# A change to a kernel

A Trainium2 kernel in raw Bass. Each change is traced through the code before it is run; then its result is given, and at the end why.

## The inputs

From the reference program:

~~~python
D_MODEL = 1024
BATCH = 1
SEQ = 128
DEPTH = 1
DEC_BATCH = 1
DEC_SEQ = 512
PAST_LEN = 128
GRID_W = 64
N_HEADS = 6
HEAD_DIM = 64
V_DIM = 2 * HEAD_DIM
ATTN_QK_WIDTH = N_HEADS * 2 * HEAD_DIM
ATTN_V_WIDTH = N_HEADS * V_DIM
N_FOURIER_GROUPS = 4
FOURIER_GROUP_DIM = 64
FOURIER_WIDTH = N_FOURIER_GROUPS * FOURIER_GROUP_DIM
IN_WIDTH = 2 * ATTN_QK_WIDTH + ATTN_V_WIDTH + FOURIER_WIDTH + 2 * D_MODEL
N_EXPERTS = 16
CAPACITY_FACTOR = 2
D_FF = 2816
ROPE_THETA = 10000.0
Q_BLOCK = 128
EPS = 1e-6
SUBLN_EPS = 1e-5
N_MOD = 6
kernel_name = 'hybrid_diffusion_diffattn_fnet_ec'
_drawn_inputs = setup_inputs
def setup_inputs(seed: int = 0) -> dict:
    key = jax.random.key(seed)
    ks = jax.random.split(key, 32)
    f32 = jnp.float32
    nrm = lambda k, shape, s: jax.random.normal(k, shape, f32) * s
    return {
        'x_prompt': nrm(ks[0], (BATCH, SEQ, D_MODEL), 1.0),
        'x_sample': nrm(ks[1], (DEC_BATCH, DEC_SEQ, D_MODEL), 1.0),
        'c': nrm(ks[2], (DEC_BATCH, D_MODEL), 1.0),
        'cache_k': nrm(ks[3], (DEC_BATCH, DEPTH, N_HEADS, PAST_LEN, 2 * HEAD_DIM), 1.0),
        'cache_v': nrm(ks[4], (DEC_BATCH, DEPTH, N_HEADS, PAST_LEN, V_DIM), 1.0),
        'c_ctx': nrm(ks[5], (D_MODEL,), 1.0),
        'w_mod': nrm(ks[6], (DEPTH, D_MODEL, N_MOD * D_MODEL), 0.5 * D_MODEL ** -0.5),
        'b_mod': nrm(ks[7], (DEPTH, N_MOD * D_MODEL), 0.02),
        'g_pre_mix': 1.0 + nrm(ks[8], (DEPTH, D_MODEL), 0.02),
        'g_post_mix': 1.0 + nrm(ks[9], (DEPTH, D_MODEL), 0.02),
        'g_pre_ffn': 1.0 + nrm(ks[10], (DEPTH, D_MODEL), 0.02),
        'g_post_ffn': 1.0 + nrm(ks[11], (DEPTH, D_MODEL), 0.02),
        'w_in': nrm(ks[12], (DEPTH, D_MODEL, IN_WIDTH), D_MODEL ** -0.5),
        'lam_q1': nrm(ks[13], (DEPTH, HEAD_DIM), 0.1),
        'lam_k1': nrm(ks[14], (DEPTH, HEAD_DIM), 0.1),
        'lam_q2': nrm(ks[15], (DEPTH, HEAD_DIM), 0.1),
        'lam_k2': nrm(ks[16], (DEPTH, HEAD_DIM), 0.1),
        'g_subln': 1.0 + nrm(ks[17], (DEPTH, V_DIM), 0.02),
        'w_proj_attn': nrm(ks[18], (DEPTH, ATTN_V_WIDTH, D_MODEL), ATTN_V_WIDTH ** -0.5),
        'w_proj_fourier': nrm(ks[19], (DEPTH, FOURIER_WIDTH, D_MODEL), FOURIER_WIDTH ** -0.5),
        'w_out': nrm(ks[20], (DEPTH, D_MODEL, D_MODEL), D_MODEL ** -0.5),
        'w_router': nrm(ks[21], (DEPTH, D_MODEL, N_EXPERTS), D_MODEL ** -0.5),
        'w_gate': nrm(ks[22], (DEPTH, N_EXPERTS, D_MODEL, D_FF), D_MODEL ** -0.5),
        'w_up': nrm(ks[23], (DEPTH, N_EXPERTS, D_MODEL, D_FF), D_MODEL ** -0.5),
        'w_down': nrm(ks[24], (DEPTH, N_EXPERTS, D_FF, D_MODEL), D_FF ** -0.5),
    }
def setup_inputs(seed=0):
    import zlib
    import numpy as np
    out = dict(_drawn_inputs(seed))
    spreads = {}
    factors = {'g_post_ffn': 8.0, 'lam_k1': 2.902, 'lam_k2': 2.874, 'g_subln': 3.295}
    for name, (base, spread) in spreads.items():
        noise = np.random.default_rng([zlib.crc32(name.encode()), seed]).standard_normal(out[name].shape)
        drawn = base * np.exp(spread * noise) if base else spread * noise
        out[name] = __import__('jax').numpy.asarray(drawn.astype(out[name].dtype))
    for name, factor in factors.items():
        out[name] = (out[name] * factor).astype(out[name].dtype)
    return out
~~~

## The kernel

This version passes the check below. Parts that the changes do not touch are left out, as marked.

~~~python
from contextlib import ExitStack
import math
import numpy as np
import concourse.bass as bass
from concourse import mybir
F32 = mybir.dt.float32
F32R = mybir.dt.float32r
U32 = mybir.dt.uint32
I32 = mybir.dt.int32
ALU = mybir.AluOpType
ACT = mybir.ActivationFunctionType
AXX = mybir.AxisListType.X
P = 128
D = 1024
KD = D // P
LAT = 512
CTX = 128
TOK = LAT + CTX
NT = TOK // P
NL = LAT // P
H = 6
DH = 64
QKV = H * 2 * DH
HALF = QKV // 2
FW = 256
# ... lines 26 to 35 left out
CT = CL + CC
NMOD = 6
NMB = NMOD * D // 512
# ... lines 39 to 44 left out
NITEM = H * NT
NG = H + 2
SB0 = 16512
def constants():
    tok = np.arange(LAT)
    half = DH // 4
# ... lines 51 to 67 left out
        return np.asarray(v, dtype=np.float32).reshape(-1, P).T
# ... lines 69 to 71 left out
def lam_rows(i):
    lam = np.concatenate([np.asarray(i[n])[0] for n in ("lam_q1", "lam_k1", "lam_q2", "lam_k2")])
    return np.tile(lam, (P, 1))
# ... lines 75 to 87 left out
def down_blocks(w_down):
    pairs = np.asarray(w_down)[0].reshape(E_, NF // 2, 2, P, D).transpose(0, 1, 3, 2, 4)
    return np.ascontiguousarray(pairs).reshape(E_, NF // 2, P, 2 * D)
def projection_blocks(w_in):
# ... lines 92 to 101 stand in the diff
def program(nc, a, o):
    w_mod, w_in, w_out = a["w_mod_blocks"], a["w_in_blocks"], a["w_out"][0]
    w_gu, w_gu_rest, w_dn = a["w_gu"], a["w_gu_rest"], a["w_dn"]
    y_prompt, y_sample, new_k, new_v = o
    with ExitStack() as ctx:
        def at(name, off, shape, dt=F32):
            return nc.alloc_sbuf_tensor_at(name, shape, dt, offset=SB0 + off)
        def sem(name):
            return ctx.enter_context(nc.semaphore(name))
        ps = ctx.enter_context(nc.psum_tensor("ps", [P, 8, 512], F32))
        xn_dram = nc.dram_tensor("xn_dram", [TOK, D], F32)
        ysum_dram = nc.dram_tensor("ysum_dram", [2 * TOK, 512], F32)
        RING = 135168
        E0 = RING + NT * D * 4
# ... lines 116 to 118 left out
        qT = at("qT", 0, [P, H, TOK])
        kT = at("kT", 15360, [P, H, KEYS])
        vr = at("vr", 33792, [P, 6, QKV])
# ... lines 122 to 128 stand in the diff
        Gs = at("Gs", 98304, [P, NT, 2, 256])
# ... lines 130 to 143 stand in the diff
        B0 = 110592
        ggrow = at("ggrow", 33792, [P, 2, D])
        row = [at(f"row{i}", B0 + 8192 + i * 4096, [P, D]) for i in range(2)]
        h2T = [at(f"h2T{i}", B0 + 16384 + i * 4096, [P, KD, P]) for i in range(2)]
        fin = at("fin", 0, [P, NT, D])
# ... lines 149 to 155 stand in the diff
        M0 = E0 + 32768
        mT = at("mT", M0, [P, KD, TOK])
        wo_hi, wo_lo = at("wo_hi", 0, [P, KD, D], F32R), at("wo_lo", E0, [P, KD, D], F32R)
# ... lines 159 to 202 left out
        idx_g = small("idx_g", [CT, 1], I32)
# ... lines 204 to 219 stand in the diff
        mod_done, mod1_ready, mod2_ready = sem("mod_done"), sem("mod1_ready"), sem("mod2_ready")
        h_even, h_odd = sem("h_even"), sem("h_odd")
        z_done, z_act, z_dve = sem("z_done"), sem("z_act"), sem("z_dve")
# ... lines 223 to 225 left out
        s_done, negm_ready, p_ready, a_ready = sem("s_done"), sem("negm_ready"), sem("p_ready"), sem("a_ready")
        aT_done, aT_ev, pv_done, o_taken, ss_done, ss_taken, o_rstd, rT_done, oT_ev = (
            sem(n) for n in ("aT_done", "aT_ev", "pv_done", "o_taken", "ss_done", "ss_taken", "o_rstd", "rT_done", "oT_ev"))
        gate_done, sig_done, pf_ev, pa_done, mg_ev = (
            sem(n) for n in ("gate_done", "sig_done", "pf_ev", "pa_done", "mg_ev"))
# ... lines 231 to 245 left out
            sem(n) for n in ("idxg_set", "idxs_set", "gathered", "scattered"))
# ... lines 247 to 253 stand in the diff
        p_chain = sem("p_chain")
        v_chain = sem("v_chain")
        x_mul, x_add = sem("x_mul"), sem("x_add")
        N_M1 = 4
# ... lines 258 to 270 stand in the diff
        def bank(u):
            return (6, 7, 4, 5)[u] if u < 4 else u % 4
# ... lines 273 to 277 left out
        QK = [u for u, x in enumerate(UNITS) if x[0] in "qk"]
        MOD_AT, MOD_T_AT = {}, {}
        behind, slot = 0, 0
        for kind, i in FLOW[N_M1:]:
            if kind == "in":
                behind, slot = min(u for u, x in enumerate(UNITS) if x[1] == i) + 1, 0
            else:
# ... lines 285 to 290 stand in the diff
        GROUPS = [[(h, NL, h % 3) for h in range(3 * g, 3 * g + 3)] for g in range(2)]
        GROUPS += [[(h, t, t) for t in range(NL)] for h in range(H)]
        items = [x for group in GROUPS for x in group]
        group_end = [sum(len(x) for x in GROUPS[:g + 1]) - 1 for g in range(NG)]
        def parts_of(i):
            return 1 if items[i][1] == NL else 2
# ... lines 297 to 314 stand in the diff
            return t if t == NL else NL - 1 - t
        def cond(t):
            return 1 if t == NL else 0
        def slab_multiplied(eng, kind, i):
            if kind == "in":
                eng.wait_ge(z_done, max(u for u, x in enumerate(UNITS) if x[1] == i) + 1)
            else:
                eng.wait_ge(mrow_done, i + 1)
# ... lines 323 to 347 left out
        def loaded(eng, kind, i):
            if kind == "in":
                eng.wait_ge(ld_slab[i % 2], 16 * (i // 2 + 2))
            elif i < 3:
                eng.wait_ge(ld_slab[i], 16)
            elif i == 3:
                eng.wait_ge(ld_slab_x, 16)
            elif i % 2 == 0:
                eng.wait_ge(ld_slab[2], 16 * ((i - N_M1) // 2 + 2))
            else:
                eng.wait_ge(ld_slab_y, 16 * ((i - N_M1) // 2 + 1))
        block = ctx.enter_context(nc.Block())
        @block.sync
        def _(sp):
            sp.dma_start(par[:, :], a["small"]).then_inc(ld_par, 16)
            for t in TILES:
                src = a["x_prompt"][0] if t == NL else a["x_sample"][0, t * P:(t + 1) * P]
                sp.dma_start(x1[:, home(t), :], src).then_inc(ld_x[t], 16)
            def load_slab(kind, i):
# ... lines 367 to 373 stand in the diff
                    elif i > N_M1 + 1:
                        slab_multiplied(sp, "mod", i - 2)
                    arrived = ld_slab[i] if i < 3 else ld_slab_x if i == 3 else (ld_slab[2], ld_slab_y)[i % 2]
                    sp.dma_start(dst[:, :, :].rearrange("p k n -> p (k n)"), w_mod[i]).then_inc(arrived, 16)
                else:
# ... lines 379 to 383 left out
                    sp.dma_start(dst[:, :, 0:n], w_in[:, c0:c0 + KD * n].rearrange("p (k n) -> p k n", k=KD)).then_inc(
# ... lines 385 to 387 left out
            sp.dma_start(rope[:, :, :, :].rearrange("p t c d -> p t (c d)"), a["rope"]).then_inc(ld_tab, 16)
            sp.dma_start(lamv[:, :], a["lam"]).then_inc(ld_lam, 16)
            for x in FLOW[N_M1:N_M1 + 3]:
# ... lines 391 to 417 stand in the diff
            sp.wait_ge(nv_stored, 16)
# ... lines 419 to 431 left out
                    sp.dma_start(dst[:, 0:1536], w_gu_rest[e, k]).then_inc(w_ld[n % RS], 16)
# ... lines 433 to 439 stand in the diff
                sp.dma_start(dst, fout[:, t, :]).then_inc(out_stored, 16)
# ... lines 441 to 536 left out
        def _(pe):
            def mm(out, lhsT, rhs, first, last, **kw):
                return pe.matmul(out, lhsT, rhs, start=first, stop=last, **kw)
# ... lines 540 to 603 left out
            def transposes(j):
# ... lines 605 to 610 left out
                src = zr[j % 3][:, :]
                for h in range(3):
                    last = pe.transpose(b[:, h * P:(h + 1) * P], src[:, h * P:(h + 1) * P], ident)
                last.then_inc(t_done, 1)
            for u, (kind, n, half, t) in enumerate(UNITS):
# ... lines 616 to 627 stand in the diff
                for i in MOD_T_AT.get(u, ()):
# ... lines 629 to 633 left out
            pe.wait_ge(ld_cache, 32)
            pe.wait_ge(ld_dft, 48)
            wait_unit(pe, 3)
            pe.wait_ge(mod_summed, NMB)
# ... lines 638 to 646 left out
            for c in range(2):
                for i in range(2 * NL):
                    t, part = divmod(i, 2)
# ... lines 650 to 693 left out
            def squares(g, i):
                pe.wait_ge(o_taken, g + 1)
                if 1 <= i:
                    pe.wait_ge(aT_ev, parts_before(min(i - 1, NITEM)))
# ... lines 698 to 700 left out
            def spread(g, i):
                pe.wait_ge(o_rstd, g + 1)
                pe.wait_ge(aT_ev, parts_before(min(i - 1, NITEM)))
                for x in range(len(GROUPS[g])):
# ... lines 705 to 727 stand in the diff
                    scores(i)
# ... lines 729 to 746 left out
                if 1 <= i <= NITEM and parts_of(i - 1) == 2:
                    turn(i - 1, 1)
# ... lines 749 to 767 stand in the diff
                                                GG1[:, c, k:k + 1].to_broadcast([P, P]), ident)
                    last.then_inc(gg_done, 1)
            def out_proj(i, part):
# ... lines 771 to 775 left out
                if i == 0 and part == 0:
                    pe.wait_ge(mg_ev, KD)
                for n in range(2):
                    for k in range(KD):
# ... lines 780 to 785 left out
                        hi, lo = mT_hi[:, k, t * P:(t + 1) * P], mT_lo[:, k, t * P:(t + 1) * P]
# ... lines 787 to 878 left out
            def inner(G, c, g):
                if G < 2:
                    x, half = divmod(c, 2)
# ... lines 882 to 929 left out
        def _(act):
# ... lines 931 to 937 left out
            def mod_copy(i):
# ... lines 939 to 942 left out
                act.activation(mrow[:, :], ps[:, 6 + i % 2, :], ACT.Copy).then_inc(mrow_ready, 1)
# ... lines 944 to 946 left out
            for k in range(1, KD, 2):
                act.wait_ge(xT_lat, k + 1)
                act.activation(hT[:, k, 0:LAT], ps[:, k % 4, :], ACT.Identity, bias=modT[:, SH1 + k, 0:1],
                               scale=A1[:, 0, k:k + 1]).then_inc(h_odd, 1)
            act.wait_ge(xT_ctx, 1)
            for k in range(4, KD):
# ... lines 953 to 958 stand in the diff
                act.wait_ge(t_done, j + 1)
                b = ps[:, 4 + j % 2, 0:HALF].rearrange("p (h t) -> p h t", h=3)
                kind, _, half, t = UNITS[QK[j]]
                h0 = 3 * half
                if kind == "q":
                    act.activation(qT[:, h0:h0 + 3, t * P:(t + 1) * P], b, ACT.Copy, scale=DH ** -0.5).then_inc(t_ev, 1)
                else:
                    act.activation(kT[:, h0:h0 + 3, P + t * P:2 * P + t * P], b, ACT.Copy).then_inc(t_ev, 1)
            for u, (kind, n, half, t) in enumerate(UNITS):
                if kind == "f" or kind == "v" or t == NL:
                    act.wait_ge(z_done, u + 1)
                if kind == "f":
                    c0, c1 = (0, LAT) if t < NL else (LAT, TOK)
                    act.activation(fT[:, half, c0:c1], ps[:, bank(u), 0:c1 - c0], ACT.Copy).then_inc(z_act, 1)
                elif kind == "v":
                    act.activation(vr[:, t + 1, half * HALF:(half + 1) * HALF], ps[:, bank(u), 0:HALF],
                                   ACT.Copy).then_inc(z_act, 1)
                elif t == NL:
# ... lines 977 to 979 left out
                    act.activation(zr[j % 3][:, :], ps[:, bank(u), 0:HALF], ACT.Copy).then_inc(z_act, 1)
                if u - 1 in QK:
# ... lines 982 to 987 stand in the diff
            for c in range(2):
                act.wait_ge(fm_done, c + 3)
                act.activation(fmT[:, c, LAT:TOK], ps[:, 2 + c, 0:CTX], ACT.Copy).then_inc(fm_ev, 1)
# ... lines 991 to 1001 left out
            def turned(i, part):
# ... lines 1003 to 1005 left out
                if g >= 1 and x == 0:
                    act.wait_ge(pv_done, g)
                j0, n = (0, 1) if parts_of(i) == 1 else ((0, 3), (3, 2))[part]
                act.activation(aT[:, j0:j0 + n, x * P:(x + 1) * P], ps[:, 4, 0:n * P].rearrange("p (j q) -> p j q", j=n),
                               ACT.Copy).then_inc(aT_ev, 1)
            def o_take(g):
                act.wait_ge(pv_done, g + 1)
                if g >= 1:
                    act.wait_ge(ss_done, g)
                    act.wait_ge(oT_ev, g)
# ... lines 1016 to 1054 stand in the diff
                act.activation(wo_hi[:, k, :], wo_sb[:, k, :], ACT.Copy).then_inc(wo_hi_ready, 1)
            for m in range(KD):
# ... lines 1057 to 1109 left out
            def result_out(e):
# ... lines 1111 to 1113 left out
                act.activation(yrB[0:64, :], ps[0:64, 4, :], ACT.Copy,
                               scale=gB[:, bass.ds(number(e), 1)]).then_inc(yb_low, 1)
# ... lines 1116 to 1132 left out
            act.wait_ge(gg2_done, 1)
            for b in range(4):
# ... lines 1135 to 1141 stand in the diff
            steps = [0]
            def link(ins):
# ... lines 1144 to 1146 left out
            for t in TILES:
                dve.wait_ge(x_rs, TILES.index(t) + 1)
                dve.tensor_scalar(xn[:, t, :], x1[:, home(t), :], rsx[:, t:t + 1], None, ALU.mult).then_inc(xn_ready, 1)
# ... lines 1150 to 1175 left out
            last.then_inc(h_even, 1)
            dve.wait_ge(ld_par, 16)
            dve.tensor_scalar(gsub[:, :], pT[:, 96:97], 1.0 - LAM_INIT, None, ALU.mult)
            dve.wait_ge(ld_lam, 16)
            for i in range(2):
                dve.tensor_tensor_reduce(zt[:, DH * i:DH * (i + 1)], lamv[:, 2 * i * DH:(2 * i + 1) * DH],
                                         lamv[:, (2 * i + 1) * DH:(2 * i + 2) * DH], 1.0, 0.0,
# ... lines 1183 to 1188 stand in the diff
                dve.wait_ge(z_done, u + 1)
                if j >= 3:
# ... lines 1191 to 1207 left out
                dve.tensor_tensor(z[:, :], z[:, :], zt[:, :], ALU.add).then_inc(z_dve, 1)
            for u, (kind, n, half, t) in enumerate(UNITS):
                if u in QK and t < NL:
# ... lines 1211 to 1216 stand in the diff
            for c in range(2):
                dve.scalar_tensor_tensor(GG1[:, c, :], modT[:, GT1:GT1 + KD, c], 0.5, pT[:, G_POST_MIX:G_POST_MIX + KD],
# ... lines 1219 to 1222 left out
            for t in range(NT):
                for c in range(2):
# ... lines 1225 to 1230 stand in the diff
                for c in range(2):
                    n = 2 * i + c
# ... lines 1233 to 1244 left out
            def mean_square(g):
                n = len(GROUPS[g])
                dve.wait_ge(ss_done, g + 1)
                dve.tensor_scalar(o_rs[:, g, 0:n], ps[:, 4, 0:n], 1.0 / (2 * DH), SUB_EPS, ALU.mult,
                                  ALU.add).then_inc(ss_taken, 1)
            def normed(g):
# ... lines 1251 to 1253 left out
                if t == NL:
                    out = oT[:, h:h + n, LAT:TOK]
                    dve.scalar_tensor_tensor(out, o_sb[:, 0:n * P].rearrange("p (j q) -> p j q", j=n), gsub[:, 0:1],
                                             ps[:, 4, 0:n * P].rearrange("p (j q) -> p j q", j=n), ALU.mult,
                                             ALU.mult).then_inc(oT_ev, 1)
# ... lines 1259 to 1273 stand in the diff
                if i - 3 in group_end:
# ... lines 1275 to 1288 stand in the diff
            def out_low(k):
# ... lines 1290 to 1299 stand in the diff
                link(dve.scalar_tensor_tensor(t_pa[:, LAT:TOK], gate[:, LAT:TOK], 1.0, ps[:, 2 + m % 2, 0:P], ALU.add,
                                              ALU.mult))
                dve.tensor_tensor(mT[:, m, :], mT[:, m, :], t_pa[:, :], ALU.add).then_inc(mg_ev, 1)
# ... lines 1303 to 1396 left out
            def tokens_scaled(e):
                dve.wait_ge(xeT_done, val(e, 1, 1))
                for c, (c0, c1) in enumerate(((0, CL), (CL, CT))):
                    src = ps[:, 6:8, 0:4 * CT].rearrange("p b (k c) -> p b k c", k=4)[:, :, :, c0:c1]
# ... lines 1401 to 1415 left out
            def turned_second(e, G):
# ... lines 1417 to 1420 left out
                for half in range(2):
                    p0 = 64 * half
                    src = ps[p0:p0 + 64, 6, 0:3 * P].rearrange("p (g y h t) -> p g y h t", g=3, y=2, h=2)[:, :, :, half, :]
# ... lines 1424 to 1455 left out
            for t in range(NT):
# ... lines 1457 to 1459 left out
                dve.tensor_tensor(fout[:, t, :], fout[:, t, :], x1[:, home(t), :], ALU.add).then_inc(f_ready, 1)
_INS = ["x_prompt", "x_sample", "c", "cache_k", "cache_v", "c_ctx", "w_mod", "b_mod", "g_pre_mix", "g_post_mix",
# ... lines 1462 to 1464 left out
def kernel(**inputs):
    import concourse.bacc as _bacc
# ... lines 1467 to 1475 stand in the diff
    given["ck"] = cached_keys(inputs["cache_k"])
    given["cv"] = cached_values(inputs["cache_v"])
# ... lines 1478 to 1481 left out
    given = {n: np.ascontiguousarray(v, dtype=np.float32) for n, v in given.items()}
# ... lines 1483 to 1489 left out
~~~

## The check

Each version is built for the chip and then run in the instruction-level simulator with its race detector on. The run must end, and the outputs must be finite and agree with the reference within bounds. A version can fail by a data race, a semaphore race, a deadlock, NaN or inf, wrong values, a read of memory that it has not written, or a refusal by the build. The simulator fills memory that was never written with NaN and refuses most reads of bytes that still belong to an earlier tile. The race detector takes semaphore waits and drains, with what follows from them, as order. Queue order serves between TensorE's matmuls and transposes, except in the row-tile case below; on another engine it does not order a compute instruction's write after an earlier compute instruction's read, whatever the distance. It also counts as data races, when nothing orders them, two engines on one PSUM bank and 32-partition quadrant, reads included; two matmuls from different row tiles of one tiling mode into one bank and quadrant; and two Pool instructions in which different Q7 cores both read or both write the same 16 partitions, the cores being counted from each operand's start partition. A wait on an engine's compute instruction covers its earlier compute instructions. Most reads of SBUF or PSUM bytes last written under another tensor's name are refused, padding included.

## Change 1, to the kernel above

~~~diff
--- before.py
+++ after.py
@@ -92,10 +92,12 @@
     w = np.asarray(w_in)[0].reshape(KD, P, -1)
     cols = [(3 * QKV, FW)] + [(i * HALF, HALF) for i in (2, 3, 0, 1, 4, 5)]
     return np.concatenate([w[:, :, c:c + n].transpose(1, 0, 2).reshape(P, KD * n) for c, n in cols], 1)
-def gate_blocks(w_in, w_fourier):
-    w = np.asarray(w_in)[0][:, 3 * QKV + FW:].reshape(KD, P, 2, KD, P).transpose(3, 1, 2, 0, 4).reshape(KD, P, 2 * KD * P)
-    f = np.asarray(w_fourier)[0].reshape(2, P, KD, P).transpose(2, 1, 0, 3).reshape(KD, P, 2 * P)
-    return np.concatenate([w, f], 2)
+def gate_blocks(w_in):
+    return np.asarray(w_in)[0][:, 3 * QKV + FW:].reshape(KD, P, 2, KD, P).transpose(3, 2, 1, 0, 4).reshape(KD, 2, P, KD * P)
+def fourier_blocks(w_fourier):
+    return np.asarray(w_fourier)[0].reshape(2, P, KD, P).transpose(2, 1, 0, 3).reshape(KD, P, 2 * P)
+def attention_blocks(w_attn):
+    return np.asarray(w_attn)[0].reshape(H, P, KD, P).transpose(2, 1, 0, 3).reshape(KD, P, H * P)
 def modulation_blocks(w_mod):
     blocks = np.asarray(w_mod)[0].reshape(KD, P, NMB, 512).transpose(2, 1, 0, 3)
     return np.ascontiguousarray(blocks).reshape(NMB, P, KD * 512)
@@ -122,7 +124,8 @@
         xn = at("xn", 52224, [P, NT, D])
         oT = at("oT", 52224, [P, H, TOK])
         fmT = at("fmT", 67584, [P, 2, TOK])
-        hT = at("hT", 72704, [P, KD, TOK])
+        hT, hT_lo = at("hT", 72704, [P, KD, TOK]), at("hT_lo", 72704, [P, KD, TOK], F32R)
+        hT_hi = at("hT_hi", RING, [P, KD, TOK], F32R)
         mrow1 = [at(f"mrow1_{i}", 46080 + i * 2048, [P, 512]) for i in range(2)]
         mrow2 = [at(f"mrow2_{i}", 52224 + i * 2048, [P, 512]) for i in range(2)]
         fT = at("fT", 93184, [P, 2, TOK])
@@ -130,14 +133,17 @@
         dftl = at("dftl", 108544, [P, NL, 2, LAT])
         dftc = at("dftc", 124928, [P, 2, CTX])
         chan = at("chan", 125952, [P, 256])
-        w_pa = at("w_pa", 93184, [P, H, D])
+        w_pa = [at(f"w_pa{m}", 15360 + m * 3072 if m < H else 41984 + (m - H) * 3072, [P, H, P]) for m in range(KD)]
         rope = at("rope", 126976, [P, NL, 2, DH])
         zr = [at(f"zr{i}", 129024 + i * 1536, [P, HALF]) for i in range(3)]
         zt = at("zt", 133632, [P, HALF])
-        gw = [at(f"gw{i}", E0 + i * 9216, [P, 18, P]) for i in range(2)]
-        aT = at("aT", E0 + 18432, [P, 5, LAT])
-        t_f = at("t_f", E0 + 28672, [P, TOK])
-        t_a = at("t_a", RING, [P, KD, TOK])
+        aT = at("aT", E0, [P, 5, LAT])
+        w_pf = [at(f"w_pf{i}", E0 + 10240 + i * 1024, [P, 2, P]) for i in range(2)]
+        gq = [at(f"gq{i}", E0 + 12288 + i * 4096, [P, KD, P]) for i in range(3)]
+        gq_lo = [at(f"gq_lo{i}", E0 + 12288 + i * 4096, [P, KD, P], F32R) for i in range(3)]
+        gq_hi = [at(f"gq_hi{i}", o_, [P, KD, P], F32R) for i, o_ in enumerate((E0 + 24576, E0 + 28672, E0 + 48128, 0))]
+        t_f = at("t_f", 113664, [P, TOK])
+        t_a = at("t_a", 93184, [P, KD, TOK])
         o_sb, o_sq = at("o_sb", 117760, [P, LAT]), at("o_sq", 119808, [P, LAT])
         t_pa = at("t_pa", 117760, [P, TOK])
         o_rs = at("o_rs", 124416, [P, NG, 4])
@@ -149,7 +155,11 @@
         fout = at("fout", 20480, [P, NT, D])
         ggrow2 = at("ggrow2", 40960, [P, 2, D])
         slab = [at(f"slab{i}", E0 + i * 16384, [P, KD, 512]) for i in range(3)]
-        slab_x, slab_y = at("slab_x", 0, [P, KD, 512]), at("slab_y", 56320, [P, KD, 512])
+        slab_x = at("slab_x", 0, [P, KD, 512])
+        slab_y = [at(f"slab_y{i}", o_, [P, KD, 512]) for i, o_ in enumerate((33792, 56320))]
+        in_slab = [at(f"in_slab{i}", E0 + i * 12288, [P, KD, HALF]) for i in range(2)]
+        in_lo = [at(f"in_lo{i}", E0 + i * 12288, [P, KD, HALF], F32R) for i in range(2)]
+        in_hi = [at(f"in_hi{i}", E0 + 24576 + i * 12288, [P, KD, HALF], F32R) for i in range(2)]
         lamv = at("lamv", E0 + 49152, [P, 4 * DH])
         sil_w = at("sil_w", E0 + 50176, [P, KD, 32])
         wo_sb = at("wo_sb", E0, [P, KD, D])
@@ -204,16 +214,20 @@
         assert SB0 + S0[0] <= 229344, S0[0]
         G_PRE_MIX, G_POST_MIX, G_PRE_FFN, G_POST_FFN, C_COL = 48, 56, 64, 72, 80
         SH1, SC1, GT1, SH2, SC2, GT2 = (KD * i for i in range(NMOD))
-        ld_par, ld_lam, ld_tab, ld_cache, ld_dft, ld_wr, ld_wp, ld_wo = (
-            sem(n) for n in ("ld_par", "ld_lam", "ld_tab", "ld_cache", "ld_dft", "ld_wr", "ld_wp", "ld_wo"))
+        ld_par, ld_lam, ld_tab, ld_cache, ld_dft, ld_wr, ld_wo = (
+            sem(n) for n in ("ld_par", "ld_lam", "ld_tab", "ld_cache", "ld_dft", "ld_wr", "ld_wo"))
         ld_x = [sem(f"ld_x{t}") for t in range(NT)]
         ld_slab = [sem(f"ld_slab{i}") for i in range(3)]
         ld_slab_x = sem("ld_slab_x")
         ld_slab_y = sem("ld_slab_y")
-        ld_gw = [sem(f"ld_gw{i}") for i in range(2)]
+        ld_gq = [sem(f"ld_gq{i}") for i in range(3)]
+        ld_wf = [sem(f"ld_wf{i}") for i in range(2)]
+        ld_wa = [sem(f"ld_wa{i}") for i in range(2)]
+        hh_ready, hl_ready, in_hi_ready, in_lo_ready, gq_hi_ready, gq_lo_ready = (
+            sem(n) for n in ("hh_ready", "hl_ready", "in_hi_ready", "in_lo_ready", "gq_hi_ready", "gq_lo_ready"))
         silu_ready = sem("silu_ready")
         x_sq, xn_ready = sem("x_sq"), sem("xn_ready")
-        lam_sum, lam_exp, lam_ready = sem("lam_sum"), sem("lam_exp"), sem("lam_ready")
+        lam_sum, lam_exp = sem("lam_sum"), sem("lam_exp")
         zero_set = sem("zero_set")
         xT_lat, xT_ctx = sem("xT_lat"), sem("xT_ctx")
         sil_zero, mrow_done, mrow_ready, mod_summed = (sem(n) for n in ("sil_zero", "mrow_done", "mrow_ready", "mod_summed"))
@@ -247,7 +261,6 @@
         pool_turn = sem("pool_turn")
         xeT_done, sil_ready, hid_ready, hidT_done, yr_ready = (
             sem(n) for n in ("xeT_done", "sil_ready", "hid_ready", "hidT_done", "yr_ready"))
-        ld_fin = [sem(f"ld_fin{t}") for t in range(NT)]
         gg2_done, gg2_ev, f_sq, f_ready, out_stored = (
             sem(n) for n in ("gg2_done", "gg2_ev", "f_sq", "f_ready", "out_stored"))
         x_rs, y_rs, x1_rs, f_rs = (sem(n) for n in ("x_rs", "y_rs", "x1_rs", "f_rs"))
@@ -258,13 +271,13 @@
         INP = [FW] + 6 * [HALF]
         FLOW = [("mod", i) for i in range(N_M1)]
         left = list(range(N_M1, NMB))
-        for n, many in enumerate((0, 2, 2, 1, 1, 1, 1)):
+        for n, many in enumerate((0, 2, 2, 2, 2, 0, 0)):
             FLOW += [("in", n)] + [("mod", left.pop(0)) for _ in range(many)]
         assert not left
         def slab_of(kind, i):
             if kind == "in":
-                return slab[i % 2]
-            return slab[i] if i < 3 else slab_x if i == 3 else (slab[2], slab_y)[i % 2]
+                return in_slab[i % 2]
+            return slab[i] if i < 3 else slab_x if i == 3 else slab_y[i % 2]
         UNITS = [("f", 0, c, t) for t in (0, NL) for c in range(2)]
         for n, kind in enumerate("kkqqvv"):
             UNITS += [(kind, 1 + n, n % 2, t) for t in range(NT)]
@@ -285,6 +298,13 @@
                 MOD_AT[behind + slot] = [i]
                 MOD_T_AT[behind + slot + 1] = [i]
                 slot += 2
+        SPLIT_AT = {}
+        for n in range(2, 7):
+            u0 = min(u for u, x in enumerate(UNITS) if x[1] == n - 1)
+            for u, piece in ((u0 + 2, 0), (u0 + 3, 1), (u0 + 3, 2), (u0 + 4, 3)):
+                SPLIT_AT.setdefault(u, []).append((n, piece))
+        def last_unit(n):
+            return max(u for u, x in enumerate(UNITS) if x[1] == n) + 1
         def wait_unit(eng, u):
             who, n = ev_of[u]
             eng.wait_ge(z_act if who == "a" else z_dve, n)
@@ -297,18 +317,26 @@
         def parts_before(i):
             return sum(parts_of(x) for x in range(i))
         SLOTS = NITEM + 4
-        PIECES = [(m, j, k) for m in range(KD) for j, n in enumerate((10, 10, 3)) for k in range(n)]
-        share = [(3, 3, 0) if i < 6 else (2, 2, 1) if i < NITEM else (7, 0, 0) for i in range(SLOTS)]
+        HT = TOK // 2
+        PIECES = [(m, j, x, k) for m in range(KD) for j, n in enumerate((KD, KD, 2)) for x in range(2) for k in range(n)]
+        share = [(6, 6, 0) if i < 6 else (3, 3, 2) if i < NITEM else (6, 0, 0) for i in range(SLOTS)]
         first_piece = [sum(sum(x) for x in share[:i]) for i in range(SLOTS + 1)]
         assert first_piece[-1] == len(PIECES)
         def pieces(i, part):
             n = first_piece[i] + sum(share[i][:part])
             return range(n, n + share[i][part])
-        def groups_done(i, part):
-            return [3 * PIECES[n][0] + PIECES[n][1] for n in pieces(i, part) if PIECES[n][2] == (9, 9, 2)[PIECES[n][1]]]
-        def gate_taken(eng, g):
-            m, j = divmod(g, 3)
-            eng.wait_ge(*((sig_done, 2 * m + j + 1) if j < 2 else (pf_ev, m + 1)))
+        def halves_done(i, part):
+            return [6 * m + 2 * j + x for m, j, x, k in (PIECES[n] for n in pieces(i, part)) if k == (KD, KD, 2)[j] - 1]
+        def splits(i):
+            return [2 * m + j + 2 for m, j, x, k in (PIECES[n] for part in range(3) for n in pieces(i, part))
+                    if j < 2 and x == 1 and k == 0 and 2 * m + j + 2 < 2 * KD]
+        def group_gone(s):
+            return 6 * (s // 2) + 2 * (s % 2) + 2
+        def high_place(s):
+            return s % 3 if s % 3 < 2 else 2 if s < 14 else 3
+        def half_taken(eng, n):
+            m, r = divmod(n, 6)
+            eng.wait_ge(*((sig_done, 4 * m + r + 1) if r < 4 else (pf_ev, 2 * m + r - 3)))
         TILES = [NL] + list(range(NL))
         LATE = list(range(NL)) + [NL]
         def home(t):
@@ -367,7 +395,7 @@
                 dst = slab_of(kind, i)
                 if kind == "mod":
                     if i == N_M1:
-                        slab_multiplied(sp, "mod", 2)
+                        sp.wait_ge(mod_done, N_M1)
                     elif i == N_M1 + 1:
                         sp.wait_ge(xT_lat, KD)
                         sp.wait_ge(xT_ctx, 1)
@@ -391,27 +419,40 @@
                 load_slab(*x)
             slab_multiplied(sp, "mod", N_M1 - 1)
             sp.dma_start(kT[:, :, 0:P], a["ck"]).then_inc(ld_cache, 16)
-            sp.dma_start(vr[:, 0, :], a["cv"]).then_inc(ld_cache, 16)
             sp.dma_start(w_r[:, :, :].rearrange("p k e -> p (k e)"), a["w_r"]).then_inc(ld_wr, 16)
             sp.dma_start(dftl[:, :, :, :], a["dftl"].rearrange("(t p) c n -> p t c n", p=P)).then_inc(ld_dft, 16)
             sp.dma_start(dftc[:, :, :], a["dftc"]).then_inc(ld_dft, 16)
             sp.dma_start(chan[:, :], a["chan"]).then_inc(ld_dft, 16)
             for x in FLOW[N_M1 + 3:]:
                 load_slab(*x)
+            slab_multiplied(sp, "mod", NMB - 2)
+            sp.dma_start(vr[:, 0, :], a["cv"]).then_inc(ld_cache, 16)
+            def attention_weights(m):
+                if m < H:
+                    sp.wait_ge(s_done, 2 * 3 + NL * (m + 1))
+                else:
+                    sp.wait_ge(pv_done, NG)
+                sp.dma_start(w_pa[m][:, :, :].rearrange("p h n -> p (h n)"), a["w_pa"][m]).then_inc(ld_wa[m // H], 16)
+            sp.wait_ge(z_done, last_unit(5))
             for m in range(KD):
+                for j in range(2):
+                    s = 2 * m + j
+                    if s >= 3:
+                        sp.wait_ge(gate_done, group_gone(s - 3))
+                    sp.dma_start(gq[s % 3][:, :, :].rearrange("p k n -> p (k n)"), a["w_gates"][m, j]).then_inc(ld_gq[s % 3], 16)
                 if m < 2:
                     sp.wait_ge(z_done, len(UNITS))
                 else:
-                    sp.wait_ge(gate_done, 3 * (m - 1))
-                if m == 2:
-                    sp.dma_start(w_pa[:, :, :], a["w_proj_attn"][0].rearrange("(h p) n -> p h n", p=P)).then_inc(ld_wp, 16)
-                sp.dma_start(gw[m % 2][:, :, :].rearrange("p k n -> p (k n)"), a["w_gates"][m]).then_inc(ld_gw[m % 2], 16)
-            sp.wait_ge(gate_done, 3 * KD)
-            sp.wait_ge(pf_ev, KD)
+                    sp.wait_ge(gate_done, 6 * (m - 1))
+                sp.dma_start(w_pf[m % 2][:, :, :].rearrange("p k n -> p (k n)"), a["w_pf"][m]).then_inc(ld_wf[m % 2], 16)
+                if m >= 4:
+                    attention_weights(m - 4)
+            for m in range(4, KD):
+                attention_weights(m)
+            sp.wait_ge(gate_done, 6 * KD)
             sp.wait_ge(oT_ev, NG)
             sp.dma_start(wo_sb[:, :, :], w_out.rearrange("(k p) n -> p k n", p=P)).then_inc(ld_wo, 16)
-            for t, m in ((NL, 1), (0, 3), (1, 4), (2, 6), (3, 7)):
-                sp.wait_ge(mg_ev, m + 1)
+            for t in LATE:
                 src = a["x_prompt"][0] if t == NL else a["x_sample"][0, t * P:(t + 1) * P]
                 sp.dma_start(x1[:, home(t), :], src).then_inc(ld_x[t], 16)
             sp.wait_ge(nk_stored, 32)
@@ -433,7 +474,7 @@
             sp.wait_ge(scattered, 16 * NT + 48 * E_)
             for t in range(NT):
                 src = ysum_dram[2 * t * P:2 * (t + 1) * P, :].rearrange("(p n) d -> p (n d)", n=2)
-                sp.dma_start(fin[:, t, :], src).then_inc(ld_fin[t], 16)
+                sp.dma_start(fin[:, t, :], src).then_inc(ld_x[t], 16)
             for t in range(NT):
                 sp.wait_ge(f_ready, t + 1)
                 dst = y_prompt[0] if t == NL else y_sample[0, t * P:(t + 1) * P]
@@ -616,12 +657,16 @@
                 if u < 4:
                     continue
                 if UNITS[u - 1][1] != n:
-                    loaded(pe, "in", n)
+                    pe.wait_ge(in_lo_ready, 4 * n)
                 if u >= 8:
                     wait_unit(pe, u - 4)
+                if n == 1:
+                    pe.wait_ge(hl_ready, t + 1)
                 for k in range(KD):
-                    last = mm(ps[:, bank(u), 0:HALF], hT[:, k, t * P:(t + 1) * P], slab_of("in", n)[:, k, 0:HALF],
-                              k == 0, k == KD - 1)
+                    hi, lo = hT_hi[:, k, t * P:(t + 1) * P], hT_lo[:, k, t * P:(t + 1) * P]
+                    mm(ps[:, bank(u), 0:HALF], hi, in_hi[n % 2][:, k, :], k == 0, False)
+                    mm(ps[:, bank(u), 0:HALF], lo, in_hi[n % 2][:, k, :], False, False)
+                    last = mm(ps[:, bank(u), 0:HALF], hi, in_lo[n % 2][:, k, :], False, k == KD - 1)
                 last.then_inc(z_done, 1)
                 if u - 1 in QK:
                     transposes(QK.index(u - 1))
@@ -705,23 +750,23 @@
                     last = pe.transpose(ps[:, 4, x * P:(x + 1) * P], o_rs[:, g, x:x + 1].to_broadcast([P, P]), ident)
                 last.then_inc(rT_done, 1)
             def gate_piece(n):
-                m, j, x = PIECES[n]
-                g = 3 * m + j
-                many = (KD, KD, 2)[j]
-                rhs = hT if j < 2 else fmT
-                lhs = gw[m % 2][:, (0, KD, 2 * KD)[j]:(KD, 2 * KD, 2 * KD + 2)[j], :]
-                if x == 0 and j == 0:
-                    pe.wait_ge(ld_gw[m % 2], 16 * (m // 2 + 1))
-                if x == 0 and g >= 2:
-                    gate_taken(pe, g - 2)
-                if x == many and g >= 1:
-                    gate_taken(pe, g - 1)
-                if x < many:
-                    mm(ps[:, 5 + g % 2, :], lhs[:, x, :], rhs[:, x, 0:LAT], x == 0, x == many - 1)
-                    return
-                for k in range(4 * (x - many), min(4 * (x - many) + 4, many)):
-                    last = mm(ps[:, 7, (g % 2) * P:(g % 2 + 1) * P], lhs[:, k, :], rhs[:, k, LAT:TOK], k == 0, k == many - 1)
-                if k == many - 1:
+                m, j, x, k = PIECES[n]
+                half, s = 6 * m + 2 * j + x, 2 * m + j
+                if k == 0 and half >= 3:
+                    half_taken(pe, half - 3)
+                out, tok = ps[:, 5 + half % 3, 0:HT], slice(x * HT, (x + 1) * HT)
+                if j == 2:
+                    if k == 0 and x == 0:
+                        pe.wait_ge(ld_wf[m % 2], 16 * (m // 2 + 1))
+                    last = mm(out, w_pf[m % 2][:, k, :], fmT[:, k, tok], k == 0, k == 1)
+                else:
+                    if k == 0 and x == 0:
+                        pe.wait_ge(gq_lo_ready, s + 1)
+                    high, low = gq_hi[high_place(s)][:, k, :], gq_lo[s % 3][:, k, :]
+                    mm(out, high, hT_hi[:, k, tok], k == 0, False)
+                    mm(out, high, hT_lo[:, k, tok], False, False)
+                    last = mm(out, low, hT_hi[:, k, tok], False, k == KD - 1)
+                if k == (KD, KD, 2)[j] - 1:
                     last.then_inc(gate_done, 1)
             for i in range(SLOTS):
                 if i < NITEM:
@@ -749,19 +794,19 @@
                 for n in pieces(i, 2):
                     gate_piece(n)
             pe.wait_ge(oT_ev, NG)
-            pe.wait_ge(ld_wp, 16)
             pe.wait_ge(p_ready, 2 * NITEM)
             for m in range(KD):
                 if m >= 2:
                     pe.wait_ge(mg_ev, m - 1)
+                pe.wait_ge(ld_wa[m // H], 16 * H if m < H else 16 * (KD - H))
                 for k in range(H):
-                    mm(ps[:, m % 2, :], w_pa[:, k, m * P:(m + 1) * P], oT[:, k, 0:LAT], k == 0, k == H - 1)
+                    mm(ps[:, m % 2, :], w_pa[m][:, k, :], oT[:, k, 0:LAT], k == 0, k == H - 1)
                 for k in range(H):
-                    last = mm(ps[:, 2 + m % 2, 0:P], w_pa[:, k, m * P:(m + 1) * P], oT[:, k, LAT:TOK], k == 0, k == H - 1)
+                    last = mm(ps[:, 2 + m % 2, 0:P], w_pa[m][:, k, :], oT[:, k, LAT:TOK], k == 0, k == H - 1)
                 last.then_inc(pa_done, 1)
                 if m == 0:
-                    gate_taken(pe, 3 * KD - 1)
-                    gate_taken(pe, 3 * KD - 2)
+                    for n in range(6 * KD - 3, 6 * KD):
+                        half_taken(pe, n)
                     for c in range(2):
                         for k in range(KD):
                             last = pe.transpose(ps[:, 4 + 2 * c + k // 4, (k % 4) * P:(k % 4 + 1) * P],
@@ -953,6 +998,24 @@
                 last = act.activation(hT[:, k, LAT:TOK], ps[:, 4 + k // 4, (k % 4) * P:(k % 4 + 1) * P], ACT.Identity,
                                       bias=modT[:, SH1 + k, 1:2], scale=A1[:, 1, k:k + 1])
             last.then_inc(h_odd, 1)
+            def in_high(n, piece):
+                if piece == 0:
+                    loaded(act, "in", n)
+                    act.wait_ge(mrow_done, 3)
+                    if n >= 3:
+                        act.wait_ge(z_done, last_unit(n - 2))
+                k = 2 * piece
+                act.activation(in_hi[n % 2][:, k:k + 2, :], in_slab[n % 2][:, k:k + 2, :], ACT.Copy).then_inc(in_hi_ready, 1)
+            act.wait_ge(h_even, KD // 2)
+            act.wait_ge(h_odd, KD // 2)
+            for t in range(NT):
+                if t == NL:
+                    act.wait_ge(h_even, KD // 2 + 1)
+                    act.wait_ge(h_odd, KD // 2 + 1)
+                act.activation(hT_hi[:, :, t * P:(t + 1) * P], hT[:, :, t * P:(t + 1) * P], ACT.Copy).then_inc(hh_ready, 1)
+                if t == 0:
+                    for piece in range(4):
+                        in_high(1, piece)
             act.wait_ge(lam_sum, 2)
             act.activation(lexp[:, :], lsum[:, :], ACT.Exp).then_inc(lam_exp, 1)
             def t_copy(j):
@@ -982,6 +1045,18 @@
                     t_copy(QK.index(u - 1))
                 for i in MOD_AT.get(u, ()):
                     mod_copy(i)
+                for x in SPLIT_AT.get(u, ()):
+                    in_high(*x)
+            def gate_high(s):
+                act.wait_ge(ld_gq[s % 3], 16 * (s // 3 + 1))
+                act.wait_ge(z_done, len(UNITS))
+                if s >= 3:
+                    act.wait_ge(gate_done, group_gone(s - 3))
+                if high_place(s) == 3:
+                    act.wait_ge(s_done, 2 * 3 + 2 * NL)
+                act.activation(gq_hi[high_place(s)][:, :, :], gq[s % 3][:, :, :], ACT.Copy).then_inc(gq_hi_ready, 1)
+            for s in range(2):
+                gate_high(s)
             for c in range(2):
                 act.wait_ge(fm_done, c + 1)
                 act.activation(fmT[:, c, 0:LAT], ps[:, c, :], ACT.Copy).then_inc(fm_ev, 1)
@@ -1016,39 +1091,40 @@
                 w = len(GROUPS[g]) * P
                 act.activation(o_sq[:, 0:w], ps[:, 4, 0:w], ACT.Square)
                 act.activation(o_sb[:, 0:w], ps[:, 4, 0:w], ACT.Copy).then_inc(o_taken, 1)
-            def half_tanh(g):
-                m, j = divmod(g, 3)
-                if j == 2:
+            def half_tanh(n):
+                m, r = divmod(n, 6)
+                if r >= 4:
                     return
-                act.wait_ge(gate_done, g + 1)
-                if j == 1 and m >= 1:
-                    act.wait_ge(pf_ev, m)
-                buf = t_a[:, KD - 1 - m, :] if j == 0 else t_f[:, :]
-                act.activation(buf[:, 0:LAT], ps[:, 5 + g % 2, :], ACT.Tanh, scale=0.5)
-                act.activation(buf[:, LAT:TOK], ps[:, 7, (g % 2) * P:(g % 2 + 1) * P], ACT.Tanh,
-                               scale=0.5).then_inc(sig_done, 1)
+                x = r % 2
+                act.wait_ge(gate_done, n + 1)
+                if r >= 2 and m >= 1:
+                    act.wait_ge(pf_ev, 2 * m - 1 + x)
+                buf = t_a[:, m, :] if r < 2 else t_f[:, :]
+                act.activation(buf[:, x * HT:(x + 1) * HT], ps[:, 5 + n % 3, 0:HT], ACT.Tanh, scale=0.5).then_inc(sig_done, 1)
             for i in range(SLOTS):
                 if i < NITEM:
                     exps(i)
                 if i - 2 in group_end:
                     o_take(group_end.index(i - 2))
-                for g in groups_done(i, 0):
-                    half_tanh(g)
+                for n in halves_done(i, 0):
+                    half_tanh(n)
                 if 1 <= i <= NITEM:
                     turned(i - 1, 0)
-                for g in groups_done(i, 1):
-                    half_tanh(g)
+                for n in halves_done(i, 1):
+                    half_tanh(n)
                 if 1 <= i <= NITEM and parts_of(i - 1) == 2:
                     turned(i - 1, 1)
-                for g in groups_done(i, 2):
-                    half_tanh(g)
+                for n in halves_done(i, 2):
+                    half_tanh(n)
+                for s in splits(i):
+                    gate_high(s)
             act.wait_ge(gg_done, 1)
             act.wait_ge(pv_done, NG)
             for b in range(4):
                 act.activation(ggrow[:, b // 2, (b % 2) * 512:(b % 2 + 1) * 512], ps[:, 4 + b, :], ACT.Copy).then_inc(gg_ev, 1)
             def merged_high(m):
                 act.wait_ge(mg_ev, m + 1)
-                act.wait_ge(gate_done, 3 * KD)
+                act.wait_ge(gate_done, 6 * KD)
                 act.activation(mT_hi[:, m, :], mT[:, m, :], ACT.Copy).then_inc(m_hi, 1)
             def out_high(k):
                 act.wait_ge(ld_wo, 16)
@@ -1135,7 +1211,7 @@
                 act.activation(ggrow2[:, b // 2, (b % 2) * 512:(b % 2 + 1) * 512], ps[:, (0, 1, 2, 7)[b], :],
                                ACT.Copy).then_inc(gg2_ev, 1)
             for t in range(NT):
-                act.wait_ge(ld_fin[t], 16)
+                act.wait_ge(ld_x[t], 48)
                 act.activation(fout[:, t, :], fin[:, t, :], ACT.Square, accum_out=ssx[:, t:t + 1]).then_inc(f_sq, 1)
         @block.vector
         def _(dve):
@@ -1183,6 +1259,19 @@
                                          ALU.mult, ALU.add, lsum[:, i:i + 1]).then_inc(lam_sum, 1)
             dve.wait_ge(lam_exp, 1)
             dve.tensor_scalar(nlam[:, :], lexp[:, 1:2], lexp[:, 0:1], LAM_INIT, ALU.subtract, ALU.subtract)
+            def in_low(n, piece):
+                dve.wait_ge(in_hi_ready, 4 * (n - 1) + piece + 1)
+                k = 2 * piece
+                dve.tensor_tensor(in_lo[n % 2][:, k:k + 2, :], in_slab[n % 2][:, k:k + 2, :],
+                                  in_hi[n % 2][:, k:k + 2, :].bitcast(F32), ALU.subtract).then_inc(in_lo_ready, 1)
+            for piece in range(4):
+                in_low(1, piece)
+            for t in range(NT):
+                dve.wait_ge(hh_ready, t + 1)
+                dve.wait_ge(z_done, 2 if t < NL else 4)
+                cols = slice(t * P, (t + 1) * P)
+                dve.tensor_tensor(hT_lo[:, :, cols], hT[:, :, cols], hT_hi[:, :, cols].bitcast(F32),
+                                  ALU.subtract).then_inc(hl_ready, 1)
             dve.wait_ge(ld_tab, 16)
             def rotate(j, u):
                 kind, n, half, t = UNITS[u]
@@ -1211,6 +1300,12 @@
                     rotate(QK.index(u), u)
                 for i in MOD_T_AT.get(u, ()):
                     mod_sum(i)
+                for x in SPLIT_AT.get(u, ()):
+                    in_low(*x)
+            def gate_low(s):
+                dve.wait_ge(gq_hi_ready, s + 1)
+                dve.tensor_tensor(gq_lo[s % 3][:, :, :], gq[s % 3][:, :, :],
+                                  gq_hi[high_place(s)][:, :, :].bitcast(F32), ALU.subtract).then_inc(gq_lo_ready, 1)
             dve.wait_ge(mod_summed, NMB)
             link(mod_bias(2 * KD, NMOD * KD))
             gain(A2, SC2, G_PRE_FFN, 1.0)
@@ -1225,6 +1320,8 @@
                     dve.wait_ge(g_done, g + 1)
                     dve.tensor_copy(Gs[:, t, c, :], ps[:, 4 + g % 3, 0:256]).then_inc(g_ev, 1)
                     g += 1
+            for s in range(2):
+                gate_low(s)
             def maxima(i):
                 w = CTX if items[i][1] == NL else P + LAT
                 dve.wait_ge(s_done, i + 1)
@@ -1259,15 +1356,16 @@
                 else:
                     dve.scalar_tensor_tensor(oT[:, h, 0:LAT], o_sb[:, :], gsub[:, 0:1], ps[:, 4, :], ALU.mult,
                                              ALU.mult).then_inc(oT_ev, 1)
-            def fourier_gated(g):
-                m, j = divmod(g, 3)
-                if j < 2:
+            def fourier_gated(n):
+                m, r = divmod(n, 6)
+                if r < 4:
                     return
-                dve.wait_ge(sig_done, 2 * m + 2)
-                dve.wait_ge(gate_done, g + 1)
-                dve.scalar_tensor_tensor(mT[:, m, 0:LAT], t_f[:, 0:LAT], 1.0, ps[:, 5 + g % 2, :], ALU.add, ALU.mult)
-                dve.scalar_tensor_tensor(mT[:, m, LAT:TOK], t_f[:, LAT:TOK], 1.0, ps[:, 7, (g % 2) * P:(g % 2 + 1) * P],
-                                         ALU.add, ALU.mult).then_inc(pf_ev, 1)
+                x = r - 4
+                tok = slice(x * HT, (x + 1) * HT)
+                dve.wait_ge(sig_done, 4 * m + 3 + x)
+                dve.wait_ge(gate_done, n + 1)
+                dve.scalar_tensor_tensor(mT[:, m, tok], t_f[:, tok], 1.0, ps[:, 5 + n % 3, 0:HT], ALU.add,
+                                         ALU.mult).then_inc(pf_ev, 1)
             for i in range(SLOTS):
                 if i < NITEM:
                     maxima(i)
@@ -1275,14 +1373,16 @@
                     mean_square(group_end.index(i - 3))
                 if i - 4 in group_end:
                     normed(group_end.index(i - 4))
-                for g in groups_done(i, 0):
-                    fourier_gated(g)
+                for n in halves_done(i, 0):
+                    fourier_gated(n)
                 if i < NITEM:
                     combine(i)
-                for g in groups_done(i, 1):
-                    fourier_gated(g)
-                for g in groups_done(i, 2):
-                    fourier_gated(g)
+                for n in halves_done(i, 1):
+                    fourier_gated(n)
+                for n in halves_done(i, 2):
+                    fourier_gated(n)
+                for s in splits(i):
+                    gate_low(s)
             def merged_low(m):
                 dve.wait_ge(m_hi, m + 1)
                 dve.tensor_tensor(mT_lo[:, m, :], mT[:, m, :], mT_hi[:, m, :].bitcast(F32), ALU.subtract).then_inc(m_lo, 1)
@@ -1290,10 +1390,10 @@
                 dve.wait_ge(wo_hi_ready, k + 1)
                 dve.tensor_tensor(wo_lo[:, k, :], wo_sb[:, k, :], wo_hi[:, k, :].bitcast(F32),
                                   ALU.subtract).then_inc(wo_lo_ready, 1)
-            dve.wait_ge(sig_done, 2 * KD)
+            dve.wait_ge(sig_done, 4 * KD)
             for m in range(KD):
                 dve.wait_ge(pa_done, m + 1)
-                gate = t_a[:, KD - 1 - m, :]
+                gate = t_a[:, m, :]
                 if m >= 1:
                     dve.wait_ge(mg_ev, m)
                 dve.scalar_tensor_tensor(t_pa[:, 0:LAT], gate[:, 0:LAT], 1.0, ps[:, m % 2, :], ALU.add, ALU.mult)
@@ -1467,9 +1567,11 @@
     from concourse.bass_utils import run_bass_kernel_spmd as _run
     nc = _bacc.Bacc("TRN2", target_bir_lowering=False, num_devices=1)
     arrays, aps = {}, {}
-    given = {n: np.ascontiguousarray(inputs[n]) for n in _INS if n in ("x_prompt", "x_sample", "w_proj_attn", "w_out")}
+    given = {n: np.ascontiguousarray(inputs[n]) for n in _INS if n in ("x_prompt", "x_sample", "w_out")}
     given["w_in_blocks"] = projection_blocks(inputs["w_in"])
-    given["w_gates"] = gate_blocks(inputs["w_in"], inputs["w_proj_fourier"])
+    given["w_gates"] = gate_blocks(inputs["w_in"])
+    given["w_pf"] = fourier_blocks(inputs["w_proj_fourier"])
+    given["w_pa"] = attention_blocks(inputs["w_proj_attn"])
     given["small"] = small_columns(inputs)
     given["lam"] = lam_rows(inputs)
     given["w_r"] = router_blocks(inputs["w_router"])
~~~

### Trace

**Step 1, the hunks.**
- Host code: gates are split per (m, j), with separate `w_pf` and `w_pa` arrays.
- Layout: `hT_lo` in place on `hT`, `hT_hi` at RING. `w_pa[m]` goes over kT/vr, and `t_a` and `t_f` go over fT/Gs/dftl. `aT`, `w_pf`, `gq`, three of the four `gq_hi`, `in_slab`, `in_hi` sit in E0, and `slab_y` becomes a pair.
- Semaphores: `ld_wp`, `lam_ready`, `ld_gw`, `ld_fin` go. `ld_gq`, `ld_wf`, `ld_wa` and six split counters come.
- Flow: modulation blocks 4..11 follow projections 1..4. `SPLIT_AT` is new.
- Gates: 288 pieces, halves of 320 columns, banks 5..7.
- sync, PE, ACT and DVE streams follow this; the final load counts on `ld_x`.

**Step 2, host layouts.** `transpose(3, 2, 1, 0, 4)` on (k, p, j, m, n) gives (m, j, p, k, n), so `[m, j]` is [128, 1024] and matches `gq`. The attention array becomes (m, p, h, n), and `w_pa[m][:, k, :]` is head k, output block m. Both agree with the matmuls.

**Step 3, projection slabs.** E0 = 135168 + 20480 = 155648. Relative to E0: in_slab 0..24576, in_hi[0] 24576..36864, in_hi[1] 36864..49152. The old slabs 0..2 cover 0..49152. Can `in_high(1, 0)` overwrite a live slab 2? `act.wait_ge(mrow_done, 3)` closes it, since block 4 and later even blocks now use `slab_y[0]`. For n = 3, `z_done` at `last_unit(1)` = 9 frees in_hi[1]. For n = 6 it is last_unit(4) = 24. The DVE's reads of the high part reach z_done through `in_lo_ready`. The wait before the first two projection loads is in left-out lines.

**Step 4, in-place lows.** DVE writes `in_lo` over `in_slab` after `in_hi_ready` 4(n-1)+piece+1: 1 for the first, 24 for the last. ACT has read each piece by then. PE waits `4 * n`. For `hT_lo`, the f32 reads of hT by units 0,1 (latent) and 2,3 (context) must be over: `z_done` 2 or 4 is waited, and `hh_ready` covers ACT. Unit 4 + t waits `hl_ready` t + 1. Each operand is produced as F32R, and the DVE reads the high part through `bitcast(F32)`.

**Step 5, hT_hi at RING.** It covers 135168..155648, where the tokens' first copy may lie. ACT has passed `xT_lat` 8 and `xT_ctx` 1, so the xn path from x1 is finished. Its counters: h_even and h_odd reach 4 + 1 each, as waited. The x1 reload follows `gate_done` 48, the last reader of hT_hi.

**Step 6, does the split loop lock?** Units of projection n start at 4 + 5(n-1). Projection 2 is split at u = 6, 7, 7, 8, and PE needs 8 low pieces at u = 9. Projection 3 is split at u = 11; sync first loads blocks 6 and 7, which need blocks 4 and 5 multiplied, at u = 5 and 7. Projection 4 is split at 16 and needs block 7, multiplied at 12. Projection 6 is split at u = 26 and waits for unit 23 and its load. ACT does `t_copy` and `mod_copy` before the split of the same u, and DVE rotates first, so PE at u is never held by it.

**Step 7, slab_y[0] at 33792..50176.** It covers mrow1 (46080..50176) and vr row 0. The first load waits `mod_done` 4; that increment is in left-out lines, as is the choice between mrow1 and mrow2. The cached values now load after `slab_multiplied(sp, "mod", NMB - 2)`, block 10, the last in this slab. The v units start at u = 24; blocks 10 and 11 are multiplied at u = 20 and 22. Slab_y[1] keeps its xT waits.

**Step 8, gate buffers.** aT 0..10240, w_pf ..12288, gq 12288..24576, high 0 and 1 ..32768. gq covers in_slab[1], last used by n = 5: sync waits `last_unit(5)`. w_pf and the high places wait all 34 units. High place 2 is 48128..52224, which is mT rows 6 and 7 (32768 + 6·2560 = 48128). Is it live when row 6 is written? Its last group is s = 11 (m = 5). `fourier_gated(40)` waits gate_done 41, long past it, and s = 14 goes to place 3. Place 3 is bytes 0..4096, inside heads 0 and 1 of qT; `s_done` 14 = 6 + 8 closes that.

**Step 9, the loads.** Load s waits group s-3: s = 3 waits 2, s = 15 waits group_gone(12) = 38. `gate_high` repeats it. w_pf[m%2] waits 6(m-1), all of m-2. The group of s = 2 is split in slot 0 (piece 8) and used at piece 36, slot 3. s = 14 is split at piece 224, slot 25, and used at 252, slot 28. Sync's `attention_weights(2)` waits s_done 18 ahead of that load, met around slot 17. No cycle.

**Step 10, piece counts and banks.** 8·36 = 288 = 6·12 + 24·8 + 4·6. Half n starts after half n-3 is taken: r = 3 gives sig_done 4m+4, r = 5 gives pf_ev 2m+2, both right. The tightest wait is r = 0 on the previous r = 3, five pieces apart. r = 3 ends at 31, 67, 103, 139 and the next starts at 36, 72, 108, 144, always in a later slot. The tanh writes t_f after pf_ev 2m-1+x, the old reader. One group per bank, so no has_written clash.

**Step 11, t_a and t_f.** t_a 93184..113664 and t_f ..116224 cover fT, Gs and part of dftl. ACT waits fm_done up to 4 before its first tanh, after PE's last read of them. DVE's Gs copies precede through g_ev. Before the change w_pa held this range to the end of the merge.

**Step 12, w_pa.** Block m < 6 is exactly kT head m (3072 bytes); `s_done` 6 + 4(m+1) ends at 30. Blocks 6 and 7, 41984..48128, miss ggrow (ends 41984) and vr row 5 (starts 49152), and wait `pv_done` 8. ld_wa totals 96 and 32, waited in full. wo_hi row 3 (12288..16384) touches w_pa[0], row 7 touches blocks 4 and 5. The loop driving `out_high` is left out; if each row follows `merged_high` of its own m, mg_ev m + 1 covers these.

**Step 13, ends.** ld_x rises 16, 32, 48, and the final squares wait 48. Net four semaphores more; the total cannot be formed here. PE takes the last three halves before the transposes into banks 4..7.

**Step 14, forecast.** No printed line leads to a failure. The riskiest new access is gq_hi[2] on mT rows 6 and 7, closed by `high_place` and the gate_done wait. What remains open includes the wait before the first two projection loads, the meaning of mod_done, the out_high loop and the semaphore total. A pass is expected.

Verdict before the run: it passes the check (chance of passing: 77 in 100).

### Result

The version passed the check. It also gave the right result on a Trainium2 chip.

## Why change 1 passed

A near version deadlocked:

~~~text
DeadlockException: Deadlock detected!
simulate(): machine quiescent with 28 timeline(s) still parked — deadlock:
  core 0 I-13240: parked on SemWait { wait: SyncWait { sync_type: semaphore, id: 158, ant_name: Some("s_done"), wait_mode: sem_ge_imm, wait_value: Some(14), wait_reg: None }, receive_overhead_ns: 8 }
  core 0 I-14213: parked on SemWait { wait: SyncWait { sync_type: semaphore, id: 128, ant_name: Some("gq_hi_ready"), wait_mode: sem_ge_imm, wait_value: Some(9), wait_reg: None }, receive_overhead_ns: 7 }
[cut]
~~~

From that version to this one:

~~~diff
--- before.py
+++ after.py
@@ -334,5 +334,5 @@
             return 6 * (s // 2) + 2 * (s % 2) + 2
         def high_place(s):
-            return s % 3 if s % 3 < 2 else 2 if s < 6 else 3
+            return s % 3 if s % 3 < 2 else 2 if s < 14 else 3
         def half_taken(eng, n):
             m, r = divmod(n, 6)
~~~

The tightest spot is the third high place. `high_place` offers `E0 + 48128`, free until mT row 6 is written, or byte 0, which holds qT heads 0 and 1. `gate_high` guards byte 0 with `act.wait_ge(s_done, 2 * 3 + 2 * NL)`, that is 14. This wait sits on ACT's in-order stream inside the item loop, so items 0 to 13 must be scored without ACT's later work.

With `s < 14` only s = 14 uses byte 0. Its split falls at piece 224, slot 25, past the item needed. Place 2 last serves s = 11, and row 6 is first written at half 40, after `gate_done` 41, so it is free.

With `s < 6`, s = 8 went to byte 0. Its split is at piece 116, in slot 11. The message shows the wait on `s_done` 14, and another on `gq_hi_ready` 9, which is `gate_low(8)`. ACT had not reached `exps(12)` or `turned(11, 0)`. PE likely stopped in slot 12; its waits are left out and the message is cut. The rule comes from the code and the message: an engine must not wait for a count that needs its own later instructions.

The trace in hindsight. Step 5 is loose where it ties `gate_done` 48 to the last reader of hT_hi: that reader is half 45, at count 46, and the wait for 48 covers it. Steps 8 and 9 decided the case: step 8 gives `s_done` 14 and sends s = 14 to place 3, step 9 puts that split at piece 224, slot 25. Recounted, both hold, but the trace never joined them into the question of whether ACT's wait can be met inside its own loop. Its named risk was the overlap with mT rows 6 and 7, the reason not to keep place 2 for s = 14; the near version broke on the opposite side.

Steps 3, 7 and 12 rested on left-out lines: the first slab waits, `mod_done`, and the loop that drives `out_high`. The pass settles these, and the semaphore total of step 13, for this version.

To carry over. When a split moves into a buffer that another phase still reads, compute the loop slot in which the waiting engine reaches the wait, and check that the awaited count needs none of that engine's later instructions.
